# A change to a kernel

A Trainium2 kernel in Tile. Each change is traced through the code before it is run; then its result is given, and at the end why.

## The inputs

From the reference program:

~~~python
D_MODEL = 1024
BATCH = 1
SEQ = 512
DEPTH = 2
N_BRANCH = 4
BRANCH_WIDTH = D_MODEL // N_BRANCH
HEAD_DIM = 64
NSA_HEADS = BRANCH_WIDTH // HEAD_DIM
NSA_CMP_LEN = 32
NSA_CMP_STRIDE = 16
NSA_CMP_HIDDEN = 2 * HEAD_DIM
NSA_SEL_LEN = 64
NSA_N_SEL = 16
NSA_WINDOW = 512
NSA_FORCE_BONUS = 1.0e4
POOL_WINDOWS = (2, 4, 8, 16)
POOL_GROUP = BRANCH_WIDTH // len(POOL_WINDOWS)
CONV_WIDTH = 3
FOX_HEADS = BRANCH_WIDTH // HEAD_DIM
ROPE_THETA = 500000.0
ROPE_DIM = HEAD_DIM // 4
Q_BLOCK = 128
NORM_EPS = 1e-6
MASK_VALUE = -1e30
IN_SPLITS = (
    NSA_HEADS * HEAD_DIM,
    6 * HEAD_DIM,
    3 * NSA_HEADS,
    BRANCH_WIDTH,
    3 * BRANCH_WIDTH,
    3 * BRANCH_WIDTH,
    FOX_HEADS,
    N_BRANCH * BRANCH_WIDTH,
    N_BRANCH * D_MODEL,
)
D_IN = sum(IN_SPLITS)
kernel_name = "hybrid_nsa_pool_conv_fox_parallel"
_drawn_inputs = setup_inputs
def setup_inputs(seed: int = 0) -> dict:
    key = jax.random.key(seed)
    ks = jax.random.split(key, 20)
    f32 = jnp.float32
    nrm = lambda k, shape, scale: jax.random.normal(k, shape, f32) * scale
    cmp_in = NSA_CMP_LEN * HEAD_DIM
    return {
        "x": nrm(ks[0], (BATCH, SEQ, D_MODEL), 1.0),
        "norm_g": 1.0 + nrm(ks[1], (DEPTH, D_MODEL), 0.05),
        "w_in": nrm(ks[2], (DEPTH, D_MODEL, D_IN), D_MODEL ** -0.5),
        "fox_f_bias": 3.0 + nrm(ks[3], (DEPTH, FOX_HEADS), 0.5),
        "cmp_pos": nrm(ks[4], (DEPTH, 2, NSA_CMP_LEN, HEAD_DIM), 0.1),
        "cmp_w1": nrm(ks[5], (DEPTH, 2, cmp_in, NSA_CMP_HIDDEN), cmp_in ** -0.5),
        "cmp_b1": nrm(ks[6], (DEPTH, 2, NSA_CMP_HIDDEN), 0.02),
        "cmp_w2": nrm(ks[7], (DEPTH, 2, NSA_CMP_HIDDEN, HEAD_DIM), NSA_CMP_HIDDEN ** -0.5),
        "cmp_b2": nrm(ks[8], (DEPTH, 2, HEAD_DIM), 0.02),
        "pool_w": nrm(ks[9], (DEPTH, len(POOL_WINDOWS), POOL_GROUP, POOL_GROUP), POOL_GROUP ** -0.5),
        "pool_scale": 1.0 + nrm(ks[10], (DEPTH, BRANCH_WIDTH), 0.1),
        "conv_w": nrm(ks[11], (DEPTH, CONV_WIDTH, BRANCH_WIDTH), CONV_WIDTH ** -0.5),
        "w_branch": nrm(ks[12], (DEPTH, N_BRANCH, BRANCH_WIDTH, D_MODEL), BRANCH_WIDTH ** -0.5),
        "w_out": nrm(ks[13], (DEPTH, D_MODEL, D_MODEL), D_MODEL ** -0.5),
        "final_norm_g": 1.0 + nrm(ks[14], (D_MODEL,), 0.05),
    }
def setup_inputs(seed=0):
    import zlib
    import numpy as np
    out = dict(_drawn_inputs(seed))
    spreads = {}
    factors = {'cmp_pos': 4.669, 'cmp_b1': 22.653, 'cmp_b2': 8.0}
    for name, (base, spread) in spreads.items():
        noise = np.random.default_rng([zlib.crc32(name.encode()), seed]).standard_normal(out[name].shape)
        drawn = base * np.exp(spread * noise) if base else spread * noise
        out[name] = __import__('jax').numpy.asarray(drawn.astype(out[name].dtype))
    for name, factor in factors.items():
        out[name] = (out[name] * factor).astype(out[name].dtype)
    return out
~~~

## The kernel

This version passes the check below. Parts that the changes do not touch are left out, as marked.

~~~python
# ... lines 1 to 3 stand in the diff
from concourse import mybir
from concourse._compat import with_exitstack
F32 = mybir.dt.float32
F32R = mybir.dt.float32r
AF = mybir.ActivationFunctionType
ALU = mybir.AluOpType
AX = mybir.AxisListType
PSUM = bass.MemoryType.PSUM
DRAM = bass.MemoryType.DRAM
T = 512
DM = 1024
# ... lines 15 to 20 stand in the diff
C_ID, C_TRI, C_MZ, C_CM, C_VAL, C_WINV, C_FIX, C_KCC, C_KCS, C_NG = (
    0, 128, 256, 768, 896, 897, 899, 931, 963, 995)
NCONST = C_NG + 24
P_B1, P_B2K, P_PSC, P_CW, P_POS, P_PW, P_W2K, P_W2V = 0, 2, 3, 5, 11, 43, 299, 427
P_B2V, P_FB = 491, 555
NPAR = 559
@with_exitstack
def trunk_kernel(ctx: ExitStack, tc: tile.TileContext, xT, w_all, par_all, const, rope, outT):
    nc = tc.nc
    PE, ACT, DVE, POOL = nc.tensor, nc.scalar, nc.vector, nc.gpsimd
    def pool(name, bufs=1, **kw):
        return ctx.enter_context(tc.tile_pool(name=name, bufs=bufs, **kw))
# ... lines 33 to 43 left out
    def f32(ap):
        return ap.bitcast(F32)
    def split(hi, lo, src, scale=None):
        if scale is None:
            ACT.activation(hi, src, AF.Copy)
            DVE.tensor_tensor(lo, src, f32(hi), ALU.subtract)
        else:
            ACT.activation(hi, src, AF.Copy, scale=scale)
            DVE.scalar_tensor_tensor(lo, src, scale, f32(hi), op0=ALU.mult, op1=ALU.subtract)
    cst = cpool.tile([128, NCONST], F32, name="cst")
    ident = cst[:, C_ID:C_ID + 128]
    ones_r = cpool.tile([128, 128], F32R, name="ones_r")
    tri_r = cpool.tile([128, 128], F32R, name="tri_r")
    x1d = dram.tile([KT, 128, T], F32, name="x1d")
    cd = dram.tile([L, 16, 128], F32, name="cd")
    class Stream:
        RAW = 4
        def __init__(self):
            self.n = L * NTILE
            self.loaded = self.done = self.taken = 0
            self.raw, self.parts = {}, {}
        def cols(self, i):
            return 800 if 16 <= i % NTILE < 20 else 1024
        def load(self):
            i = self.loaded
            if i >= self.n:
                return
            self.loaded += 1
            c = self.cols(i)
            t = sb([128, 1024], "wr", self.RAW)
            nc.sync.dma_start(t[:, :c], w_all[i // NTILE, i % NTILE, :, :c])
            self.raw[i] = t
        def split(self, upto):
            while self.done <= min(upto, self.n - 1):
                i = self.done
                self.done += 1
                c = self.cols(i)
                r = self.raw.pop(i)
                h = sb([128, 1024], "wh", 2, F32R)
                l = sb([128, 1024], "wl", 2, F32R)
                split(h[:, :c], l[:, :c], r[:, :c])
                self.parts[i] = (h, l)
                self.load()
        def take(self):
            i = self.taken
            self.taken += 1
            self.split(i)
            return i, self.parts.pop(i)
    ws = Stream()
    xh, xl = [None] * KT, [None] * KT
    par = None
    state = {}
# ... lines 96 to 99 left out
    def add_square(src, first):
        sq = temp()
        ACT.activation(sq, src, AF.Square)
# ... lines 103 to 105 left out
        else:
            DVE.tensor_tensor(state["sq"], state["sq"], sq, ALU.add)
    def stats():
        sq = state["sq"]
        sh, sl = sb([128, T], "pth", 2, F32R), sb([128, T], "ptl", 2, F32R)
        split(sh, sl, sq)
        p = psum("s", 2)
        for tt in range(4):
            c = slice(tt * 128, tt * 128 + 128)
            PE.matmul(p[:, 2 * tt:2 * tt + 2], sh[:, c], ones_r[:, 0:2], start=(tt == 0), stop=False)
            PE.matmul(p[:, 2 * tt:2 * tt + 2], sl[:, c], ones_r[:, 0:2], start=False, stop=(tt == 3))
        rt = sb([128, 4], "rtok", 2)
        DVE.tensor_scalar(rt, p[:, 0:8].rearrange("p (a b) -> p a b", b=2)[:, :, 0],
                          1.0 / DM, 1e-6, op0=ALU.mult, op1=ALU.add)
        POOL.tensor_tensor(rt, rt, nhalf, ALU.pow)
        dg = temp()
        for tt in range(4):
            DVE.tensor_scalar(dg[:, tt * 128:tt * 128 + 128], ident, rt[:, tt:tt + 1], None, op0=ALU.mult)
        dh, dl = sb([128, T], "pth", 2, F32R), sb([128, T], "ptl", 2, F32R)
        split(dh, dl, dg)
        p2 = psum("s", 2)
        PE.matmul(p2, ones_r, dh, start=True, stop=False)
        PE.matmul(p2, ones_r, dl, start=False, stop=True)
# ... lines 129 to 136 stand in the diff
        rh, rl = rhs
        for n, (a, k) in enumerate(order):
            w = wl if a == 2 else wh
            r = rl if a == 1 else rh
# ... lines 141 to 152 stand in the diff
        return t
# ... lines 154 to 184 stand in the diff
        for kv in range(2):
            src = slice(64 * kv, 64 * kv + 64)
            bf = sb([128, 16, 32], "y", 16)
            DVE.memset(bf[:, :, 31:32], 0.0)
            for two in range(2):
                for ch in range(2):
                    DVE.tensor_tensor(
                        bf[64 * two:64 * two + 64, ch * 8:ch * 8 + 8, 0:31],
# ... lines 193 to 198 stand in the diff
            parts = []
            for ch in range(2):
# ... lines 201 to 206 stand in the diff
        if ch == 0:
# ... lines 208 to 236 stand in the diff
        s, t = sb([128, 32], "kcf", 3), sb([128, 32], "kcf", 3)
        DVE.stream_shuffle(s, r, mask=SWAP)
# ... lines 239 to 263 stand in the diff
        flat = pc.rearrange("p a h n -> p (a h) n")
        for half in range(2):
            p = psum("s", 2)
            for j in range(8):
                qt, h = half * 2 + j // 4, j % 4
                PE.matmul(p[:, j * 64:j * 64 + 64], q[h][:, qt * 128:qt * 128 + 128], kc,
                          start=(j == 0), stop=(j == 7))
            pv = p.rearrange("p (j two n) -> p j two n", two=2, n=32)
# ... lines 272 to 298 stand in the diff
            PE.matmul(o, vc[32 * h:32 * h + 32, :], ph[32 * h:32 * h + 32, :], start=True, stop=False,
                      tile_position=(32 * h, 0))
            PE.matmul(o, vc[32 * h:32 * h + 32, :], pl[32 * h:32 * h + 32, :], start=False, stop=True,
                      tile_position=(32 * h, 0))
# ... lines 303 to 308 stand in the diff
        accs = [psum("s", 2), psum("s", 2), psum("pt", 2), psum("pt", 2)]
        for kp in range(4):
            i, (wh, wl) = ws.take()
            for a in range(3):
                for kk in range(2):
                    k = kp * 2 + kk
                    w = (wl if a == 2 else wh)[:, kk * 400:kk * 400 + 400]
                    x = (xl if a == 1 else xh)[k]
                    for tt in range(4):
                        PE.matmul(accs[tt][:, 0:400], x[:, tt * 128:tt * 128 + 128], w,
                                  start=(k == 0 and a == 0), stop=(kp == 3 and kk == 1 and a == 2))
# ... lines 320 to 334 stand in the diff
        DVE.tensor_tensor(z, gz[:, :, 12:16],
                          par[:, P_FB:P_FB + 4].rearrange("p (o h) -> p o h", o=1).to_broadcast([128, 4, 4]),
                          ALU.add)
# ... lines 338 to 355 stand in the diff
            PE.matmul(p[:, 0:16], tri_r, part, start=(n == 0), stop=False)
            for b in range(3):
# ... lines 358 to 371 stand in the diff
            self.o, self.fresh, self.last = o, fresh, last
            self.P, self.pt = {}, {}
        def begin(self):
            if self.head is not None:
                self.ck = sb([128, T], "ck", 2)
                src = cd[state["l"], 4 * self.head:4 * self.head + 4, :].rearrange("a p -> (a p)")
                POOL.dma_start(self.ck, src.partition_broadcast(128))
        def S(self, qt):
            n = 128 * (qt + 1)
            q, (kh, kl) = self.q(), self.k()
            P = sb([128, T], "p", 5)
            self.P[qt] = P
            if self.head is not None:
                cq = state["cs"][:, self.head, qt:qt + 1]
                DVE.tensor_scalar(P[:, :n], self.ck[:, :n], cq, None, op0=ALU.subtract)
                DVE.tensor_tensor(P[:, n - 128:n], P[:, n - 128:n], cst[:, C_MZ + 384:C_MZ + 512], ALU.add)
                bias = P[:, :n]
            else:
                bias = cst[:, C_MZ + 512 - n:C_MZ + 512]
            s = psum("s", 2)
            qs = q[:, qt * 128:qt * 128 + 128]
            PE.matmul(s[:, :n], qs, kh[:, :n], start=True, stop=False)
            PE.matmul(s[:, :n], qs, kl[:, :n], start=False, stop=True)
            nm, sm = sb([128, 1], "nm", 4), sb([128, 1], "sm", 4)
            DVE.tensor_tensor_reduce(out=P[:, :n], in0=s[:, :n], in1=bias, scale=1.0, scalar=3e38,
# ... lines 397 to 405 stand in the diff
                 ((0, 2, 0), (0, 3, 128), (1, 2, 256), (1, 3, 384)),
                 ((2, 2, 0), (2, 3, 128), (3, 3, 256)))
        def T(self, b):
            p = psum("pt", 2)
            for kb, qt, c in self.BANKS[b]:
                PE.transpose(p[:, c:c + 128], self.P[qt][:, kb * 128:kb * 128 + 128], ident)
            n = 512 if b == 1 else 384
            h, lo = sb([128, T], "pth", 2, F32R), sb([128, T], "ptl", 2, F32R)
            split(h[:, :n], lo[:, :n], p[:, :n])
            self.pt[b] = (h, lo)
        def PV(self, b):
            if b == 0 and self.fresh:
                state["O"] = psum("o", 1)
            O, V = state["O"], state["V"]
            h, lo = self.pt.pop(b)
            base = 0 if b == 0 else 256
            k0 = 2 if b == 2 else 0
            for kk in range(2):
                kb = k0 + kk
                w = 128 if (kk == 1 and b != 1) else 256
                dst = O[:, base + 256 - w:base + 256]
                src = slice(kk * 256, kk * 256 + w)
                for j, part in enumerate((h, lo)):
                    PE.matmul(dst, V[:, kb, self.vset, :], part[:, src],
# ... lines 430 to 440 stand in the diff
            o = state["no"][h // 2]
            d = slice(64 * (h % 2), 64 * (h % 2) + 64)
# ... lines 443 to 451 stand in the diff
            if h % 2 == 0:
                state["fo"] = sb([128, T], "o", 2)
            o = state["fo"]
# ... lines 455 to 495 stand in the diff
                DVE.scalar_tensor_tensor(r[d], s[d], cst[d, C_WINV + f:C_WINV + f + 1], u[d],
# ... lines 497 to 507 stand in the diff
        p = psum("d", 3)
# ... lines 509 to 527 stand in the diff
            p = psum("s" if i % 2 else "pt", 2)
            n = 0
            for kt in range(2):
                yh, yl = state["y"][i, kt]
                c = slice((2 * i + kt) * 128, (2 * i + kt) * 128 + 128)
                for w, r in ((wh, yh), (wh, yl), (wl, yh)):
                    PE.matmul(p, w[:, c], r, start=(n == 0), stop=(n == 5))
                    n += 1
            if i == 0:
                ws.split(i0 + 1)
            sg = state["sig"][i]
            DVE.tensor_tensor(sg, p, sg, ALU.mult)
            if tot is None:
                tot = sg
            else:
                DVE.tensor_tensor(tot, tot, sg, ALU.add)
        h, lo = sb([128, T], "st", 20, F32R), sb([128, T], "st", 20, F32R)
        split(h, lo, tot)
        return h, lo
    nc.sync.dma_start(cst, const)
    ws.load()
    xr = []
    for k in range(KT):
        t = temp()
        nc.sync.dma_start(t, xT[k * 128:k * 128 + 128, :])
        xr.append(t)
        if k in (2, 4, 6):
            ws.load()
# ... lines 556 to 559 left out
    ACT.activation(ones_r, onesf[:, 0:128], AF.Copy)
    ACT.activation(tri_r, cst[:, C_TRI:C_TRI + 128], AF.Copy)
    def x_parts(k, src, g):
        xh[k], xl[k] = sb([128, T], "xh", 8, F32R), sb([128, T], "xl", 8, F32R)
        split(xh[k], xl[k], src, scale=g)
    ws.split(0)
    for k in range(KT):
# ... lines 567 to 569 left out
    for k in range(KT):
        if k == 0:
            ACT.activation(sqs, xr[k], AF.Square)
        else:
            ACT.activation(xr[k], xr[k], AF.Square)
            DVE.tensor_tensor(sqs, sqs, xr[k], ALU.add)
    par = load_par(0)
    for l in range(L):
        state["l"] = l
        state["gate"], state["y"], state["sig"] = {}, {}, {}
        Cp, Sp = sb([128, T], "ropeC", 1), sb([128, T], "ropeS", 1)
        nc.sync.dma_start(Cp, rope[0])
        nc.sync.dma_start(Sp, rope[1])
        rhs = (xh, xl)
        g0 = dense(rhs, ev_kcvc)
        for _ in range(23):
            next(g0)
        state["rt"], state["rb"] = stats()
        DVE.tensor_tensor(Cp, Cp, state["rb"], ALU.mult)
# ... lines 589 to 657 stand in the diff
            if m:
                for i in range(4):
                    run(dense(rhs, ev_merge(i)))
            a, b = branches(m)
            ah.append(a)
            al.append(b)
        if l + 1 < L:
            par = load_par(l + 1)
        last = l + 1 == L
        xn_all = []
        src = xT.rearrange("(k p) t -> k p t", p=128) if l == 0 else x1d
        def ev_out(m, xres):
            def g(acc):
                DVE.tensor_tensor(xres, acc, xres, ALU.add)
                if last:
                    xn_all.append(xres)
                else:
# ... lines 675 to 686 stand in the diff
        DVE.scalar_tensor_tensor(t, xn_all[m], cst[:, C_NG + 16 + m:C_NG + 17 + m], rb,
                                 op0=ALU.mult, op1=ALU.mult)
        nc.sync.dma_start(outT[m * 128:m * 128 + 128, :], t)
def _constants(np):
    f = np.float32
    c = np.zeros((128, NCONST - 24), f)
    p = np.arange(128)
    c[:, C_ID:C_ID + 128] = np.eye(128, dtype=f)
    c[:, C_TRI:C_TRI + 128] = (p[:, None] <= p[None, :])
    c[:, C_MZ + 384:C_MZ + 512] = np.where(p[None, :] > p[:, None], f(BIG), f(0))
    n = np.arange(32)
    for qt in range(4):
        ok = (16 * n + 31)[None, :] <= (qt * 128 + p)[:, None]
        ok[:, 31] = False
        c[:, C_CM + 32 * qt:C_CM + 32 * qt + 32] = np.where(ok, f(0), f(BIG))
    c[:, C_VAL] = p >= 31
    t = np.arange(16)
    for tl in range(2):
        for half in range(2):
# ... lines 706 to 708 left out
            c[r, C_FIX + 16 * tl:C_FIX + 16 * tl + 16] = f(1) / np.minimum(t + 1, w).astype(f)
    def tables(pos):
        half = 8
        inv = np.power(f(500000.0), -np.arange(half, dtype=f) / f(half)).astype(f)
        ang = (pos.astype(f)[None, :] * inv[:, None]).astype(f)
        C = np.ones((128, len(pos)), f)
        S = np.zeros((128, len(pos)), f)
        for o in (0, 64):
            C[o:o + 8] = C[o + 8:o + 16] = np.cos(ang)
            S[o:o + 8] = -np.sin(ang)
            S[o + 8:o + 16] = np.sin(ang)
        return C, S
    c[:, C_KCC:C_KCC + 32], c[:, C_KCS:C_KCS + 32] = tables(16 * n + 31)
    return c, np.stack(tables(np.arange(T)))
def _layout(np, a):
    f = np.float32
    c, rope = _constants(np)
    ng = np.concatenate([a["norm_g"][l].reshape(8, 128).T for l in range(L)]
                        + [a["final_norm_g"].reshape(8, 128).T], axis=1)
    const = np.concatenate([c, ng], axis=1)
    kv = lambda j: list(range(256 + 64 * j, 320 + 64 * j))
    run = lambda s: list(range(s, s + 128))
    w_all = np.zeros((L, NTILE, 128, 1024), f)
    par = np.zeros((L, 128, NPAR), f)
    for l in range(L):
        w = a["w_in"][l]
        def feat(cols, w=w):
            return w[:, cols].reshape(8, 128, 128).transpose(1, 0, 2).reshape(128, 1024)
        w1 = a["cmp_w1"][l].reshape(2, 16, 128, 128)
        hid = lambda k, ch: w1[k, ch * 8:ch * 8 + 8].transpose(1, 0, 2).reshape(128, 1024)
        tiles = [feat(kv(0) + kv(1)), feat(kv(2) + kv(4)), feat(run(0)), feat(run(128))]
        for n, (i, h) in enumerate(GATES):
            tiles.append(feat(run(2448 + 256 * i + 128 * h)))
            if n < 4:
                tiles.append(hid(n // 2, n % 2))
        vc = kv(3) + kv(5) + list(range(2188, 2444)) + list(range(640, 652)) + list(range(2444, 2448))
        wv = w[:, vc].reshape(4, 2, 128, 400).transpose(0, 2, 1, 3).reshape(4, 128, 800)
        for k in range(4):
            tiles.append(np.concatenate([wv[k], np.zeros((128, 224), f)], axis=1))
        for h in range(2):
            tiles += [feat(run(1676 + 128 * h)), feat(run(1932 + 128 * h))]
        for h in range(2):
            tiles += [feat(run(s + 128 * h)) for s in (908, 1420, 1164)]
        tiles += [feat(run(652)), feat(run(780))]
        for m in range(8):
            tiles += [feat(run(3472 + 1024 * i + 128 * m)) for i in range(4)]
            tiles.append(a["w_branch"][l].reshape(8, 128, 1024)[:, :, m * 128:m * 128 + 128]
                         .transpose(1, 0, 2).reshape(128, 1024))
        wo = a["w_out"][l]
        tiles += [feat(run(128 * m), wo) for m in range(8)]
        w_all[l] = np.stack(tiles)
        p = par[l]
        p[:, P_B1:P_B1 + 2] = a["cmp_b1"][l].T
        p[:, P_B2K] = np.tile(a["cmp_b2"][l, 0], 2)
        p[:, P_PSC:P_PSC + 2] = a["pool_scale"][l].reshape(2, 128).T
        p[:, P_CW:P_CW + 6] = a["conv_w"][l].reshape(3, 2, 128).transpose(2, 1, 0).reshape(128, 6)
        p[:, P_POS:P_POS + 32] = a["cmp_pos"][l].transpose(0, 2, 1).reshape(128, 32)
# ... lines 766 to 768 left out
        p[:, P_W2K:P_W2K + 128] = np.tile(a["cmp_w2"][l, 0], (1, 2))
# ... lines 770 to 774 left out
def kernel(**inputs):
    import numpy as _np
    import concourse.bacc as _bacc
    from concourse.bass_utils import run_bass_kernel_spmd as _run
# ... lines 779 to 781 left out
    for name in _INS:
        a = _np.ascontiguousarray(laid[name])
        arrays[f"in_{name}_dram"] = a
        args.append(nc.dram_tensor(f"in_{name}_dram", a.shape, mybir.dt.from_np(a.dtype), kind="ExternalInput").ap())
    args.append(nc.dram_tensor("out_0_dram", (DM, T), F32, kind="ExternalOutput").ap())
# ... lines 787 to 790 left out
~~~

## The check

Each version is built for the chip and then run in the instruction-level simulator with its race detector on. The run must end, and the outputs must be finite and agree with the reference within bounds. A version can fail by a data race, a semaphore race, a deadlock, NaN or inf, wrong values, a read of memory that it has not written, or a refusal by the build. The simulator fills memory that was never written with NaN and refuses most reads of bytes that still belong to an earlier tile. Tile gives a tile its slot at its first write; tiles of one tag take their slots in the order in which the code first writes them, while other ready work may be reordered; a deadlock over slots is found when the kernel is built.

## Change 1, to the kernel above

~~~diff
--- before.py
+++ after.py
@@ -1,3 +1,4 @@
+import itertools
 from contextlib import ExitStack
 import concourse.bass as bass
 import concourse.tile as tile
@@ -15,6 +16,8 @@
 L = 2
 KT = 8
 NTILE = 80
+ACT_NORM = (1, 3)
+FILL = 6
 GATES = [(0, 0), (2, 0), (0, 1), (2, 1), (1, 0), (3, 0), (1, 1), (3, 1)]
 BIG = 1e30
 SWAP = [(i + 8) % 16 if i < 16 else i for i in range(32)]
@@ -129,8 +132,22 @@
         rb = sb([128, T], "rstd", 1)
         ACT.activation(rb, p2, AF.Copy)
         return rt, rb
+    bg = []
+    def pump_bg(n):
+        while n > 0 and bg:
+            try:
+                next(bg[0])
+                n -= 1
+            except StopIteration:
+                bg.pop(0)
+    def drain(keep=0):
+        while len(bg) > keep:
+            for _ in bg[0]:
+                pass
+            bg.pop(0)
     def dense(rhs, evac):
         i, (wh, wl) = ws.take()
+        drain(2)
         acc = psum("d", 3)
         order = [(a, k) for k in range(7) for a in (0, 1)] + [(2, k) for k in range(7)]
         order += [(a, 7) for a in range(3)]
@@ -141,12 +158,18 @@
             PE.matmul(acc, w[:, k * 128:k * 128 + 128], r[k], start=(n == 0), stop=(n == 23))
             if n == 4:
                 ws.split(i + 1)
+            if n % 2:
+                pump_bg(1)
             if n == 23:
-                evac(acc)
+                bg.append(evac(acc))
             yield
     def run(gen):
         for _ in gen:
             pass
+    def run_with(gen, other, every):
+        for n, _ in enumerate(gen):
+            if other is not None and n % every == every - 1:
+                next(other, None)
     def scaled(acc):
         t = temp()
         DVE.tensor_tensor(t, acc, state["rb"], ALU.mult)
@@ -154,31 +177,41 @@
     def roped(acc):
         t, s = temp(), temp()
         DVE.tensor_tensor(t, acc, state["C"], ALU.mult)
+        yield
         DVE.stream_shuffle(s, acc, mask=SWAP)
+        yield
         DVE.tensor_tensor(s, s, state["S"], ALU.mult)
+        yield
         DVE.tensor_tensor(t, t, s, ALU.add)
+        yield
         return t
-    def q_stacks(t):
+    def q_stacks(dst, t):
         a, b = sb([128, T], "st", 20, F32R), sb([128, T], "st", 20, F32R)
         ACT.activation(a[0:64], t[0:64], AF.Copy)
         ACT.activation(b[64:128], t[64:128], AF.Copy)
+        yield
         DVE.tensor_tensor(a[64:128], t[0:64], f32(a[0:64]), ALU.subtract)
+        yield
         DVE.tensor_tensor(b[0:64], t[64:128], f32(b[64:128]), ALU.subtract)
-        return [a, b]
-    def k_stacks(t):
-        out = []
+        dst.extend([a, b])
+        yield
+    def k_stacks(dst, t):
         for o in (0, 64):
             h, lo = sb([128, T], "st", 20, F32R), sb([128, T], "st", 20, F32R)
             src = t[o:o + 64]
-            for d in (o, 64 - o):
-                ACT.activation(h[d:d + 64], src, AF.Copy, scale=-0.125)
-            for d in (0, 64):
-                DVE.scalar_tensor_tensor(lo[d:d + 64], src, -0.125, f32(h[o:o + 64]),
-                                         op0=ALU.mult, op1=ALU.subtract)
-            out.append((h, lo))
-        return out
+            e = 64 - o
+            ACT.activation(h[o:o + 64], src, AF.Copy, scale=-0.125)
+            yield
+            DVE.scalar_tensor_tensor(lo[o:o + 64], src, -0.125, f32(h[o:o + 64]),
+                                     op0=ALU.mult, op1=ALU.subtract)
+            ACT.activation(h[e:e + 64], src, AF.Copy, scale=-0.125)
+            yield
+            ACT.activation(lo[e:e + 64], f32(lo[o:o + 64]), AF.Copy)
+            dst.append((h, lo))
+            yield
     def ev_kcvc(acc):
         z = scaled(acc)
+        yield
         zv = z.rearrange("p (n c two) -> p c n two", c=8, two=2)
         pos = par[:, P_POS:P_POS + 32].rearrange("p (c two) -> p c two", two=2)
         blks = []
@@ -193,6 +226,7 @@
                         zv[src, :, ch:ch + 31, two],
                         pos[src, ch * 8:ch * 8 + 8, two:two + 1].to_broadcast([64, 8, 31]),
                         ALU.add)
+                    yield
             blks.append(bf)
         state["blk"] = []
         for kv in range(2):
@@ -201,6 +235,7 @@
                 b = sb([128, 8, 64], "y", 16, F32R)
                 split(b[:, :, 0:32], b[:, :, 32:64], blks[kv][:, ch * 8:ch * 8 + 8, :])
                 parts.append(b)
+                yield
             state["blk"].append(parts)
     def hidden(kv, ch):
         i, (wh, wl) = ws.take()
@@ -208,29 +243,34 @@
             state["hid_ps"] = psum("o", 1)
         p = state["hid_ps"]
         b = state["blk"][kv][ch]
+        ws.split(i + 1)
         for c in range(8):
             PE.matmul(p[:, 0:64], wh[:, c * 128:c * 128 + 128], b[:, c, :],
                       start=(ch == 0 and c == 0), stop=False)
-            if c == 2:
-                ws.split(i + 1)
         for c in range(8):
             PE.matmul(p[:, 0:32], wl[:, c * 128:c * 128 + 128], b[:, c, 0:32],
                       start=False, stop=(ch == 1 and c == 7))
+        yield
         if ch == 1:
             hf = sb([128, 32], "hf", 2)
             DVE.tensor_reduce(hf, p[:, 0:64].rearrange("p (two n) -> p n two", two=2),
                               axis=AX.X, op=ALU.add)
             ACT.activation(hf, hf, AF.Silu, bias=par[:, P_B1 + kv:P_B1 + kv + 1])
             state["hid%d" % kv] = hf
+            yield
     def cmp_k():
         hf = state["hid0"]
         buf = sb([128, T], "pth", 2, F32R)
         hl, wk = buf[:, 256:320], buf[:, 0:256]
         split(hl[:, 0:32], hl[:, 32:64], hf)
+        yield
         split(wk[:, 0:128], wk[:, 128:256], par[:, P_W2K:P_W2K + 128])
+        yield
+        yield
         p = psum("o", 1)
         PE.matmul(p[:, 0:64], wk[:, 0:128], hl, start=True, stop=False)
         PE.matmul(p[:, 0:32], wk[:, 128:256], hl[:, 0:32], start=False, stop=True)
+        yield
         r = sb([128, 32], "kcf", 3)
         DVE.tensor_reduce(r, p[:, 0:64].rearrange("p (two n) -> p n two", two=2), axis=AX.X, op=ALU.add)
         DVE.tensor_scalar(r, r, par[:, P_B2K:P_B2K + 1], None, op0=ALU.add)
@@ -239,25 +279,33 @@
         DVE.tensor_tensor(s, s, cst[:, C_KCS:C_KCS + 32], ALU.mult)
         DVE.tensor_tensor(t, r, cst[:, C_KCC:C_KCC + 32], ALU.mult)
         DVE.tensor_tensor(t, t, s, ALU.add)
+        yield
         kc = sb([128, 64], "kc", 1, F32R)
         split(kc[:, 0:32], kc[:, 32:64], t, scale=-0.125)
         state["kc"] = kc
+        yield
     def cmp_v():
         hf = state["hid1"]
         rep = hf.rearrange("p (o n) -> p o n", o=1).to_broadcast([128, 4, 32])
         buf = sb([128, T], "pth", 2, F32R)
         hh, hlo, wv = buf[:, 0:128], buf[:, 128:256], buf[:, 256:384]
         split(hh.rearrange("p (a n) -> p a n", a=4), hlo.rearrange("p (a n) -> p a n", a=4), rep)
+        yield
         split(wv[:, 0:64], wv[:, 64:128], par[:, P_W2V:P_W2V + 64])
+        yield
+        yield
         p = psum("o", 1)
         PE.matmul(p[:, 0:128], hh, wv, start=True, stop=False)
         PE.matmul(p[:, 0:64], hlo, wv[:, 0:64], start=False, stop=True)
+        yield
         r = sb([128, 64], "vcf", 1)
         DVE.tensor_reduce(r, p[:, 0:128].rearrange("p (two n) -> p n two", two=2), axis=AX.X, op=ALU.add)
         DVE.tensor_tensor(r, r, par[:, P_B2V:P_B2V + 64], ALU.add)
+        yield
         vc = sb([128, 128], "vc", 1, F32R)
         split(vc[:, 0:64], vc[:, 64:128], r)
         state["vc"] = vc
+        yield
     def cmp_attention():
         kc, vc, q, g = state["kc"], state["vc"], state["nq"], state["g"]
         pc = sb([128, 4, 4, 32], "p", 5)
@@ -272,27 +320,35 @@
             t = temp()
             tv = t[:, 0:256].rearrange("p (j n) -> p j n", n=32)
             ACT.activation(tv, pv[:, :, 1, :], AF.Copy)
+            yield
             DVE.tensor_tensor(flat[:, half * 8:half * 8 + 8, :], pv[:, :, 0, :], tv, ALU.add)
+            yield
         for qt in range(4):
             m = cst[:, C_CM + qt * 32:C_CM + qt * 32 + 32].rearrange("p (o n) -> p o n", o=1)
             DVE.tensor_tensor(pc[:, qt], pc[:, qt], m.to_broadcast([128, 4, 32]), ALU.add)
+        yield
         nm, sm = sb([128, 16], "cnm", 1), sb([128, 16], "csm", 1)
         DVE.tensor_reduce(nm, flat, axis=AX.X, op=ALU.min)
         def bc(a):
             return a.rearrange("p (a o) -> p a o", o=1).to_broadcast([128, 16, 32])
+        yield
         DVE.tensor_tensor(flat, flat, bc(nm), ALU.subtract)
         ACT.activation(flat, flat, AF.Exp, scale=-1.0)
+        yield
         DVE.tensor_reduce(sm, flat, axis=AX.X, op=ALU.add)
         DVE.reciprocal(sm, sm)
         DVE.tensor_tensor(sm.rearrange("p (a h) -> p a h", h=4), sm.rearrange("p (a h) -> p a h", h=4),
                           g[:, :, 0:4], ALU.mult)
         DVE.tensor_scalar(sm[:, 0:4], sm[:, 0:4], cst[:, C_VAL:C_VAL + 1], None, op0=ALU.mult)
         DVE.tensor_tensor(flat, flat, bc(sm), ALU.mult)
+        yield
+        yield
         pt = psum("pt", 2)
         for qt in range(4):
             PE.transpose(pt[:, qt * 128:qt * 128 + 128], pc[:, qt].rearrange("p h n -> p (h n)"), ident)
         ph, pl = sb([128, T], "pth", 2, F32R), sb([128, T], "ptl", 2, F32R)
         split(ph, pl, pt)
+        yield
         state["no"] = [sb([128, T], "o", 2), sb([128, T], "o", 2)]
         for h in range(4):
             o = psum("s", 2)
@@ -303,6 +359,7 @@
             d = state["no"][h // 2][64 * (h % 2):64 * (h % 2) + 64]
             ACT.activation(d, o[64:128], AF.Copy)
             DVE.tensor_tensor(d, o[0:64], d, ALU.add)
+            yield
     def v_group(l):
         rt = state["rt"]
         V = sb([128, 4, 6, 128], "V", 1, F32R)
@@ -320,15 +377,25 @@
                 if a == 0:
                     ws.split(i + 1)
         gz = sb([128, 4, 16], "gz", 1)
-        for tt in range(4):
-            r = rt[:, tt:tt + 1]
-            split(V[:, tt, :, 0:64], V[:, tt, :, 64:128],
-                  accs[tt][:, 0:384].rearrange("p (s d) -> p s d", d=64), scale=r)
-            DVE.tensor_scalar(gz[:, tt, :], accs[tt][:, 384:400], r, None, op0=ALU.mult)
-        state["V"] = V
+        state["gz"] = gz
+        def evac():
+            for tt in range(4):
+                r = rt[:, tt:tt + 1]
+                split(V[:, tt, :, 0:64], V[:, tt, :, 64:128],
+                      accs[tt][:, 0:384].rearrange("p (s d) -> p s d", d=64), scale=r)
+                DVE.tensor_scalar(gz[:, tt, :], accs[tt][:, 384:400], r, None, op0=ALU.mult)
+                yield
+            state["V"] = V
+        bg.append(evac())
+    def decay(l):
+        gz = state["gz"]
+        nc.scalar.preload_act_table_set("natural_log_exp_and_others")
         g = sb([128, 4, 12], "g", 1)
-        ACT.activation(g, gz[:, :, 0:12], AF.Sigmoid)
+        ACT.activation(g, gz[:, :, 0:12], AF.Exp, scale=-1.0)
+        DVE.tensor_scalar(g, g, 1.0, None, op0=ALU.add)
+        DVE.reciprocal(g, g)
         state["g"] = g
+        yield
         def s16(tag, bufs=1):
             return sb([128, 4, 4], tag, bufs)
         z, a, e, u, c, lg = (s16("fz%d" % j) for j in range(6))
@@ -338,18 +405,23 @@
         DVE.tensor_scalar(a, z, -1.0, None, op0=ALU.mult)
         DVE.tensor_tensor(a, z, a, ALU.max)
         ACT.activation(e, a, AF.Exp, scale=-1.0)
+        yield
         DVE.tensor_scalar(u, e, 1.0, None, op0=ALU.add)
         DVE.tensor_scalar(c, u, 1.0, None, op0=ALU.subtract)
         DVE.tensor_tensor(c, e, c, ALU.subtract)
         ACT.activation(lg, u, AF.Ln)
         DVE.reciprocal(u, u)
+        yield
         DVE.tensor_tensor(c, c, u, ALU.mult)
         DVE.tensor_tensor(lg, lg, c, ALU.add)
         DVE.tensor_scalar(z, z, 0.0, None, op0=ALU.min)
         DVE.tensor_tensor(z, z, lg, ALU.subtract)
         zh, zl = sb([128, 16], "zh", 1, F32R), sb([128, 16], "zl", 1, F32R)
         zf = z.rearrange("p a h -> p (a h)")
+        yield
         split(zh, zl, zf)
+        yield
+        yield
         p = psum("o", 1)
         n = 0
         for part in (zh, zl):
@@ -358,14 +430,19 @@
                 PE.matmul(p[:, 4 + 4 * b:16], ones_r, part[:, 0:12 - 4 * b],
                           start=False, stop=(n == 1 and b == 2))
             n += 1
+        yield
         cs = sb([128, 4, 4], "cs", 1)
         DVE.tensor_copy(cs, p[:, 0:16].rearrange("p (a h) -> p h a", h=4))
         state["cs"] = cs
+        yield
+        yield
         p2 = psum("o", 1)
         PE.transpose(p2[0:16, 0:128], cs.rearrange("p h a -> p (h a)"), ident)
+        yield
         ct = sb([16, 128], "ct", 1)
         DVE.tensor_copy(ct, p2[0:16, 0:128])
         POOL.dma_start(cd[l], ct)
+        yield
     class Unit:
         def __init__(self, q, k, vset, o, fresh, last, g=None, head=None):
             self.q, self.k, self.vset, self.g, self.head = q, k, vset, g, head
@@ -397,9 +474,13 @@
                                      op0=ALU.add, op1=ALU.min, accum_out=nm)
             ACT.activation(P[:, :n], P[:, :n], AF.Exp, bias=nm, scale=-1.0, accum_out=sm)
             DVE.reciprocal(sm, sm)
-            if self.g is not None:
-                DVE.tensor_scalar(P[:, :n], P[:, :n], sm, state["g"][:, qt, self.g:self.g + 1],
-                                  op0=ALU.mult, op1=ALU.mult)
+            g = None if self.g is None else state["g"][:, qt, self.g:self.g + 1]
+            if qt in ACT_NORM:
+                if g is not None:
+                    DVE.tensor_tensor(sm, sm, g, ALU.mult)
+                ACT.activation(P[:, :n], P[:, :n], AF.Copy, scale=sm)
+            elif g is not None:
+                DVE.tensor_scalar(P[:, :n], P[:, :n], sm, g, op0=ALU.mult, op1=ALU.mult)
             else:
                 DVE.tensor_scalar(P[:, :n], P[:, :n], sm, None, op0=ALU.mult)
         BANKS = (((0, 0, 0), (0, 1, 128), (1, 1, 256)),
@@ -430,11 +511,16 @@
                               start=(self.fresh and b == 0 and kb == 0 and j == 0),
                               stop=(self.last and b == 2 and kk == 1 and j == 1))
             if b == 2 and self.last:
-                self.o(O)
+                bg.insert(0, self.o(O))
+                next(bg[0])
     def finish_y(y, gate):
         DVE.tensor_tensor(y, y, gate, ALU.mult)
+        yield
         h, lo = sb([128, T], "y", 16, F32R), sb([128, T], "y", 16, F32R)
-        split(h, lo, y)
+        ACT.activation(h, y, AF.Copy)
+        yield
+        DVE.tensor_tensor(lo, y, f32(h), ALU.subtract)
+        yield
         return h, lo
     def nsa_out(h):
         def f(O):
@@ -443,9 +529,11 @@
             t = temp()
             ACT.activation(t[d], O[64:128], AF.Copy)
             DVE.tensor_tensor(t[d], O[0:64], t[d], ALU.add)
+            yield
             DVE.tensor_tensor(o[d], o[d], t[d], ALU.add)
+            yield
             if h % 2:
-                state["y"][0, h // 2] = finish_y(o, state["gate"][0, h // 2])
+                state["y"][0, h // 2] = yield from finish_y(o, state["gate"][0, h // 2])
         return f
     def fox_out(h):
         def f(O):
@@ -455,41 +543,54 @@
             d = slice(64 * (h % 2), 64 * (h % 2) + 64)
             ACT.activation(o[d], O[64:128], AF.Copy)
             DVE.tensor_tensor(o[d], O[0:64], o[d], ALU.add)
+            yield
             if h % 2:
-                state["y"][3, h // 2] = finish_y(o, state["gate"][3, h // 2])
+                state["y"][3, h // 2] = yield from finish_y(o, state["gate"][3, h // 2])
         return f
     def ev_conv(kind, f):
         def g(acc):
             t = scaled(acc)
+            yield
             if kind == "x":
                 state["cx"] = t
             elif kind == "c":
                 u = state["cx"]
                 DVE.tensor_tensor(u, u, t, ALU.mult)
+                yield
                 def w(j):
                     return par[:, P_CW + 3 * f + j:P_CW + 3 * f + j + 1]
-                DVE.tensor_scalar(t, u, w(2), None, op0=ALU.mult)
+                ACT.activation(t, u, AF.Copy, scale=w(2))
+                yield
                 DVE.scalar_tensor_tensor(t[:, 1:T], u[:, 0:T - 1], w(1), t[:, 1:T], op0=ALU.mult, op1=ALU.add)
+                yield
                 DVE.scalar_tensor_tensor(t[:, 2:T], u[:, 0:T - 2], w(0), t[:, 2:T], op0=ALU.mult, op1=ALU.add)
                 state["cy"] = t
+                yield
             else:
                 DVE.tensor_tensor(t, t, state["cy"], ALU.mult)
-                state["y"][2, f] = finish_y(t, state["gate"][2, f])
+                yield
+                state["y"][2, f] = yield from finish_y(t, state["gate"][2, f])
         return g
     def ev_pool(f):
         def g(acc):
             u = scaled(acc)
+            yield
             def step(src, sh, p0):
                 d = temp()
                 DVE.tensor_copy(d[p0:128, 0:sh], src[p0:128, 0:sh])
                 DVE.tensor_tensor(d[p0:128, sh:T], src[p0:128, sh:T], src[p0:128, 0:T - sh], ALU.add)
                 return d
             s2 = step(u, 1, 0)
+            yield
             if f == 0:
                 lo_s, hi_s = s2, step(s2, 2, 64)
             else:
-                s8 = step(step(s2, 2, 0), 4, 0)
+                s4 = step(s2, 2, 0)
+                yield
+                s8 = step(s4, 4, 0)
+                yield
                 lo_s, hi_s = s8, step(s8, 8, 64)
+            yield
             r = temp()
             for p0, s in ((0, lo_s), (64, hi_s)):
                 d = slice(p0, p0 + 64)
@@ -497,11 +598,14 @@
                                          op0=ALU.mult, op1=ALU.subtract)
                 DVE.tensor_tensor(r[d, 0:16], s[d, 0:16], cst[d, C_FIX + 16 * f:C_FIX + 16 * f + 16], ALU.mult)
                 DVE.tensor_tensor(r[d, 0:16], r[d, 0:16], u[d, 0:16], ALU.subtract)
+                yield
             rh, rl = sb([128, T], "t", 8, F32R), sb([128, T], "t", 8, F32R)
             split(rh, rl, r)
+            yield
             wp = sb([128, 256], "wp", 1, F32R)
             split(wp[:, 0:128], wp[:, 128:256], par[:, P_PW + 128 * f:P_PW + 128 * f + 128])
             state["pool_mm"] = (rh, rl, wp, f)
+            yield
         return g
     def pool_mix():
         rh, rl, wp, f = state.pop("pool_mm")
@@ -509,19 +613,27 @@
         PE.matmul(p, wp[:, 0:128], rh, start=True, stop=False)
         PE.matmul(p, wp[:, 0:128], rl, start=False, stop=False)
         PE.matmul(p, wp[:, 128:256], rh, start=False, stop=True)
+        yield
         t = temp()
         DVE.scalar_tensor_tensor(t, p, par[:, P_PSC + f:P_PSC + f + 1], state["gate"][1, f],
                                  op0=ALU.mult, op1=ALU.mult)
+        yield
         yh, yl = sb([128, T], "y", 16, F32R), sb([128, T], "y", 16, F32R)
-        split(yh, yl, t)
+        ACT.activation(yh, t, AF.Copy)
         state["y"][1, f] = (yh, yl)
+        yield
+        DVE.tensor_tensor(yl, t, f32(yh), ALU.subtract)
+        yield
     def ev_merge(i):
         def g(acc):
             t = scaled(acc)
+            state["sig"][i] = t
+            yield
             ACT.activation(t, t, AF.Sigmoid)
-            state["sig"][i] = t
+            yield
         return g
     def branches(m):
+        drain()
         i0, (wh, wl) = ws.take()
         tot = None
         for i in range(4):
@@ -589,69 +701,94 @@
         DVE.tensor_tensor(Sp, Sp, state["rb"], ALU.mult)
         state["C"], state["S"] = Cp, Sp
         run(g0)
+        state["nk"], state["nq"], state["fq"], state["fk"] = [], [], [], []
         def ev_kskw(acc):
-            state["ks"], state["kw"] = k_stacks(roped(acc))
+            t = yield from roped(acc)
+            yield from k_stacks(state["nk"], t)
+        def ev_nq(acc):
+            t = yield from roped(acc)
+            yield from q_stacks(state["nq"], t)
+        def ev_fq(acc):
+            t = scaled(acc)
+            yield
+            yield from q_stacks(state["fq"], t)
+        def ev_fk(acc):
+            t = scaled(acc)
+            yield
+            yield from k_stacks(state["fk"], t)
         run(dense(rhs, ev_kskw))
-        state["nq"], state["fq"], state["fk"] = [], [], []
         for f in range(2):
-            run(dense(rhs, lambda acc: state["nq"].extend(q_stacks(roped(acc)))))
+            run(dense(rhs, ev_nq))
+        v_group(l)
         def ev_gate(i, f):
             def g(acc):
                 t = scaled(acc)
                 gt = sb([128, T], "y", 16)
+                yield
                 ACT.activation(gt, t, AF.Silu)
                 state["gate"][i, f] = gt
+                yield
             return g
+        ch = None
         for n, (i, f) in enumerate(GATES):
-            run(dense(rhs, ev_gate(i, f)))
+            run_with(dense(rhs, ev_gate(i, f)), ch if n > 4 else None, 3)
             if n < 4:
-                hidden(n // 2, n % 2)
-            elif n == 5:
-                cmp_k()
-            elif n == 6:
-                cmp_v()
-        v_group(l)
-        cmp_attention()
+                hd = hidden(n // 2, n % 2)
+                next(hd)
+                bg.insert(0, hd)
+            if n == 3:
+                drain()
+                ch = itertools.chain(cmp_k(), cmp_v())
+        drain()
+        run(ch)
         units = []
         for h in range(4):
-            units.append(Unit(lambda h=h: state["nq"][h], lambda: state["ks"], 0, None, True, False, g=4 + h))
-            units.append(Unit(lambda h=h: state["nq"][h], lambda: state["kw"], 1, nsa_out(h), False, True, g=8 + h))
+            units.append(Unit(lambda h=h: state["nq"][h], lambda: state["nk"][0], 0, None, True, False, g=4 + h))
+            units.append(Unit(lambda h=h: state["nq"][h], lambda: state["nk"][1], 1, nsa_out(h), False, True, g=8 + h))
         for h in range(4):
             units.append(Unit(lambda h=h: state["fq"][h], lambda h=h: state["fk"][h], 2 + h, fox_out(h),
                               True, True, head=h))
         def filler():
             for f in range(2):
-                yield from dense(rhs, lambda acc: state["fq"].extend(q_stacks(scaled(acc))))
-                yield from dense(rhs, lambda acc: state["fk"].extend(k_stacks(scaled(acc))))
+                yield from dense(rhs, ev_fq)
+                yield from dense(rhs, ev_fk)
             for f in range(2):
                 for kind in "xcb":
                     yield from dense(rhs, ev_conv(kind, f))
             yield from dense(rhs, ev_pool(0))
-            d = dense(rhs, ev_pool(1))
-            for n in range(12):
-                next(d)
-                yield
-            pool_mix()
-            yield from d
-            for i in range(4):
+            yield from with_mix(dense(rhs, ev_pool(1)))
+            yield from with_mix(dense(rhs, ev_merge(0)))
+            for i in range(1, 4):
                 yield from dense(rhs, ev_merge(i))
-                if i == 0:
-                    pool_mix()
+        def with_mix(d):
+            for n, _ in enumerate(d):
+                if n == 21:
+                    mx = pool_mix()
+                    next(mx)
+                    bg.append(mx)
+                yield
         fill = filler()
-        steps = 4 * len(units) + 4
-        for s in range(steps):
-            for u, lag, kind, b in ((s // 4 - 1, s % 4, "PV", {0: 0, 2: 1, 3: 2}),
-                                    (s // 4 - 1, s % 4, "T", {1: 1, 2: 2}),
-                                    (s // 4, s % 4, "T", {3: 0})):
-                if 0 <= u < len(units) and lag in b:
-                    getattr(units[u], kind)(b[lag])
-            u = s // 4
-            if u < len(units):
-                if s % 4 == 0:
-                    units[u].begin()
-                units[u].S(s % 4)
-            for _ in range(6):
+        side = itertools.chain(decay(l), cmp_attention())
+        for n in range(48):
+            next(fill)
+            if n % 2:
+                next(side, None)
+        run(side)
+        plan = {"PV": {5: 0, 7: 1, 8: 2}, "T": {3: 0, 5: 1, 6: 2}, "S": {0: 0, 1: 1, 2: 2, 3: 3}}
+        for s in range(4 * len(units) + 5):
+            for kind in ("PV", "T", "S"):
+                for u in (s // 4 - 2, s // 4 - 1, s // 4):
+                    b = plan[kind].get(s - 4 * u)
+                    if 0 <= u < len(units) and b is not None:
+                        if kind == "S" and b == 0:
+                            if u == 8:
+                                while len(state["fk"]) < 4:
+                                    next(fill)
+                            units[u].begin()
+                        getattr(units[u], kind)(b)
+            for _ in range(FILL):
                 next(fill, None)
+        drain()
         run(fill)
         ah, al = [], []
         for m in range(KT):
@@ -675,12 +812,15 @@
                     x_parts(m, xres, cst[:, C_NG + 8 * (l + 1) + m:C_NG + 8 * (l + 1) + m + 1])
                     POOL.dma_start(x1d[m], xres)
                 add_square(xres, m == 0)
+                yield
             return g
         nxh = []
         for m in range(KT):
             xres = sb([128, T], "xh", 8) if last else temp()
             nc.sync.dma_start(xres, src[m])
             run(dense((ah, al), ev_out(m, xres)))
+            if m == KT - 1:
+                drain()
     rt, rb = stats()
     for m in range(KT):
         t = temp()
~~~

### Trace

1. The hunks in order.
- Head: `itertools` import, `ACT_NORM`, `FILL`.
- `bg`, `pump_bg` and `drain` are added. `dense` drains to 2, pumps on odd `n`, and appends its evacuation to `bg` (PSUM tag "d", 3 slots).
- `roped`, `q_stacks`, `k_stacks` and `ev_kcvc` become generators (tags "t", "st", "y").
- `hidden`, `cmp_k`, `cmp_v` and `cmp_attention` get yields (PSUM "o", "s", "pt").
- `v_group` queues its evacuation. `decay` is split off, with Exp and reciprocal for the sigmoid.
- `Unit.S` normalises on ScalarE for qt 1 and 3. `PV` puts its output generator at the front of `bg`.
- `finish_y`, the conv, pool and merge evacuations and `pool_mix` become generators. `branches` drains first.
- Layer loop: `v_group(l)` moves to directly after the two nq denses, ahead of the gates. There is a new filler, `side`, and a plan of lag 8.
- The output loop yields and drains.
- No hunk touches `Stream` or `_layout`.

2. "d" slots. Can four accumulators be live? `drain(2)` stands before `psum("d", 3)`, so at most two queued evacuations plus the new tile exist. `pool_mix` takes one more at n=21. In the pool(1) dense the queue starts as [nsa_out(3) with 4 yields left, pool(0) with 7]. The pumps at n=1,3,...,21 number 11, exactly 4+7. So pool(0)'s accumulator has been read, `state["pool_mm"]` is set, and only the current accumulator and the mix are live. This closes.

3. pool(1) during merge(0). The mix had 4 yields, one taken at once and one at n=23, leaving 2. `fox_out(0)` yields only once and that yield is already consumed, so `drain(2)` pops it. pool(1) has 1+1+2+1+2+1+1 = 9 yields. 2+9 = 11 pumps fall by n=21, so `state.pop("pool_mm")` finds its entry.

4. "st" tiles: nk 4, nq 4, fq 4, fk 8 make 20, within the 20 slots. `len(state["fk"]) < 4` guards unit 8.

5. "o" bank, one slot. `hidden(0, 1)`'s reduce is at the front of `bg` and the next gate dense pumps it before `hidden(1, 0)` takes a new "o". cmp_k, cmp_v and decay run in sequence, and `run(side)` ends before the units start. This closes.

6. Operands. `ACT.activation(P, P, AF.Copy, scale=sm)` takes a [128,1] pointer scale; the Trainium skill's ScalarE page allows scale as a per-partition pointer. `ACT.activation(lo[e:e+64], f32(lo[o:o+64]))` reads what the preceding VectorE op wrote, and Tile orders the two. The sigmoid as 1/(1+exp(-x)) is mathematically equal. The behaviour of `preload_act_table_set` is not printed, so nothing rests on it.

7. The moved `v_group(l)` and the weight stream. `ws.take()` hands out tiles by a running counter: `i = self.taken; self.taken += 1`. Hence the order of takes must equal the order of `tiles` in `_layout`. That list, unchanged:
- 0 `kv(0)+kv(1)`, 1 `kv(2)+kv(4)`, 2 and 3 the two nq tiles.
- GATES loop: n=0 gives 4 gate, 5 hid; n=1: 6, 7; n=2: 8, 9; n=3: 10, 11; n=4..7: 12, 13, 14, 15.
- 16 to 19: the four `wv` tiles of 800 columns padded with 224 zeros.
- 20 onward: fq, fk and the rest.

In the old code the takes ran kcvc 0, kskw 1, nq 2-3, gates and hidden 4-15, `v_group` 16-19. They match.

8. New takes: kcvc 0, ks/kw 1, `for f in range(2): run(dense(rhs, ev_nq))` 2 and 3, then `v_group(l)` with `for kp in range(4): i, (wh, wl) = ws.take()`, taking 4, 5, 6, 7. Those are gate, hid, gate, hid. Does some line reorder the stream? The DMA reads `w_all[i // NTILE, i % NTILE, :, :c]`, a straight index, and `w_all[l] = np.stack(tiles)` is the printed layout. Nothing remaps. V would be formed from gate and hidden weights: finite but wrong.

9. Continuing: gate n=0 takes 8, `hidden(0, 0)` 9; n=1: 10, 11; n=2: 12, 13; n=3: 14, 15. Gate n=4 takes tile 16, gates 5 to 7 take 17, 18, 19. The filler resumes at 20, so the totals align again; only 4-19 are permuted.

10. Width of tile 16. `cols` is `return 800 if 16 <= i % NTILE < 20 else 1024`. `load` fills `t[:, :800]` and `Stream.split` writes `h[:, :800]` and `l[:, :800]` of `sb([128, 1024], "wh", 2, F32R)` and its "wl" twin. Columns 800 to 1023 of this tile have no writer: 224 columns, 896 bytes per partition.

11. The reader in gate n=4: `PE.matmul(acc, w[:, k * 128:k * 128 + 128], r[k], ...)`.
- k=0, first trip: 0:128, written.
- k=5: 640:768, written.
- k=6: 768:896, of which 800:896 is unwritten.
- k=7: 896:1024, wholly unwritten.

Could the zero padding of `w_all` save it? No: the DMA stops at column 800. The slot of the 2-deep "wh" tag last held tile 14, a full 1024-column tile, so those bytes still belong to an earlier tile. The simulator refuses such a read.

12. Does anything stop the run sooner? `v_group` reads `kk * 400:kk * 400 + 400`, up to column 800 of tiles 4-7, which are 1024 wide and written. Hidden reads tiles 9, 11, 13 and 15 in full, all written. Values up to there stay finite, and the wrong V would show only in a finished output.

13. Ranking. The permuted weights would give wrong values at the end, on every schedule. The read of columns 800-1023 of tile 16 in the fifth gate dense of layer 0 comes earlier and is equally certain, since it is fixed by program indices. The forecast is a refused read of bytes that this tile never wrote.

Verdict before the run: it reads memory that it has not written, or goes out of bounds (chance of passing: 3 in 100).

### Result

The version read memory that it had not written, or went out of bounds.

~~~text
RuntimeError: Attempt to read data for sbuf tensor wh_733 (id: 128) accessed memory that's potentially conflicting with
  - wh_676 (line 42, id: 120)
~~~

## Trying a fix

Steps 10 and 11 found it: wh_733 (id 128) fits tile 16, split only to column 800, and the read beyond that meets bytes of the earlier wh_676 (id 120). The layout and the width rule must follow the new take order, 4 to 7 for v_group.

~~~diff
--- before.py
+++ after.py
@@ -67,5 +67,5 @@
             self.raw, self.parts = {}, {}
         def cols(self, i):
-            return 800 if 16 <= i % NTILE < 20 else 1024
+            return 800 if 4 <= i % NTILE < 8 else 1024
         def load(self):
             i = self.loaded
@@ -878,12 +878,12 @@
         hid = lambda k, ch: w1[k, ch * 8:ch * 8 + 8].transpose(1, 0, 2).reshape(128, 1024)
         tiles = [feat(kv(0) + kv(1)), feat(kv(2) + kv(4)), feat(run(0)), feat(run(128))]
+        vc = kv(3) + kv(5) + list(range(2188, 2444)) + list(range(640, 652)) + list(range(2444, 2448))
+        wv = w[:, vc].reshape(4, 2, 128, 400).transpose(0, 2, 1, 3).reshape(4, 128, 800)
+        for k in range(4):
+            tiles.append(np.concatenate([wv[k], np.zeros((128, 224), f)], axis=1))
         for n, (i, h) in enumerate(GATES):
             tiles.append(feat(run(2448 + 256 * i + 128 * h)))
             if n < 4:
                 tiles.append(hid(n // 2, n % 2))
-        vc = kv(3) + kv(5) + list(range(2188, 2444)) + list(range(640, 652)) + list(range(2444, 2448))
-        wv = w[:, vc].reshape(4, 2, 128, 400).transpose(0, 2, 1, 3).reshape(4, 128, 800)
-        for k in range(4):
-            tiles.append(np.concatenate([wv[k], np.zeros((128, 224), f)], axis=1))
         for h in range(2):
             tiles += [feat(run(1676 + 128 * h)), feat(run(1932 + 128 * h))]
~~~

The four 800-column tiles now sit at 4 to 7, where v_group takes them, and the twelve gate and hidden tiles fill 8 to 19 at full width. The total stays 80, so tiles from 20 on keep their places. No on-chip space is added. The remaining risk is a second fault in the interleaved evacuations, with state read too early, which the first stop hid. Chance of passing: 88 in 100.

The patched version passed the check.

The run confirms that the new layout and the new width rule let the build and the simulator finish with values within bounds; the patched version was not run on a chip. The patch cures the fault, adds no ordering and keeps all of the change. The two halves ran only together, so neither is proven alone. The state read too early that the forecast feared did not appear.

## Why change 1 failed

The deciding rule comes from the code: `Stream.take` hands out tiles by a counter, and `cols` sets a tile's width by index alone, whoever takes it. The checker's refusal of bytes of an earlier tile made the mismatch visible. Before the change `v_group` took 16 to 19 and read only to column 800, so the short split was enough.

A chip would be harmed too (not run): stale weights would enter the gate, and tiles 4 to 19 would reach wrong consumers.

The trace in hindsight. Steps 7 to 11 decided it and hold: counting takes against `tiles`, then comparing the 800 written columns with the 1024 read. The result bears out step 12, that nothing stopped the run sooner. The permuted weights of step 8 were a second effect of the same slip, masked by the earlier stop; a patch of `cols` alone would have left them. The patched version does not have them, since its `_layout` puts the `wv` tiles at 4 to 7. Step 6 rested nothing on `preload_act_table_set`, and the passing run gave no cause to look there.

To carry over. When a consumer of a counter-driven stream is moved, recount its takes against the order in which the host lays out the tiles and against any width keyed to an index. Compare the columns written with the columns read for each tile whose consumer changed.
